# A change to a kernel

A Trainium2 kernel in raw Bass. Each change is traced through the code before it is run; then its result is given, and at the end why.

## The inputs

From the reference program:

~~~python
D_MODEL = 2048
BATCH = 1
SEQ = 256
DEPTH = 1
N_MEM = 256
BRANCH_W = 1024
N_BRANCH = 3
CHUNK = 128
SG_GROUPS = 8
SG_GROUP_W = BRANCH_W // SG_GROUPS
SSM_GROUP_W = 16
SSM_GROUPS = BRANCH_W // SSM_GROUP_W
SSM_STATE = 64
XA_HEADS = 4
XA_HEAD_DIM = BRANCH_W // XA_HEADS
N_IN = 7 * BRANCH_W + N_BRANCH * D_MODEL
EPS = 1e-6
DT_MIN = 1e-3
DT_MAX = 1e-1
EIG_CLIP = 1e-4
N_MIXERS = 2
GRID_W = 64
N_HEADS = 16
HEAD_DIM = D_MODEL // N_HEADS
WIN_H_MAX = 8
WIN_W = 16
CONV_WIDTH = 31
D_FF = 4 * D_MODEL
N_CONV_LAYERS = (DEPTH + N_MIXERS - 1) // N_MIXERS
N_NA_LAYERS = DEPTH // N_MIXERS
NORM_EPS = 1e-5
_drawn_inputs = setup_inputs
def setup_inputs(seed=0):
    out = dict(first_inputs(seed))
    for name, value in second_inputs(seed + 1).items():
        if name != "x":
            out[name + "_2"] = value
    return out
def setup_inputs(seed=0):
    import zlib
    import numpy as np
    out = dict(_drawn_inputs(seed))
    spreads = {}
    factors = {'mem_norm_g': 8.0,
     'sg_ln_g': 18.998,
     'sg_ln_b': 64.0,
     'ssm_a_re': 64.0,
     'ssm_a_im': 27.88,
     'ssm_log_dt': 28.112,
     'ssm_b_re': 38.296,
     'ssm_b_im': 38.296,
     'ssm_c_re': 37.992,
     'ssm_c_im': 38.536,
     'glu_w': 16.614,
     'glu_b': 64.0,
     'norm_mix_g_2': 6.061,
     'norm_ffn_g_2': 3.997,
     'final_norm_g_2': 7.809,
     'conv_b_pw1_2': 6.134,
     'conv_b_dw_2': 10.161,
     'conv_ln_g_2': 5.571,
     'conv_ln_b_2': 6.591,
     'conv_b_pw2_2': 4.078,
     'sg_b': 3.342}
    for name, (base, spread) in spreads.items():
        noise = np.random.default_rng([zlib.crc32(name.encode()), seed]).standard_normal(out[name].shape)
        drawn = base * np.exp(spread * noise) if base else spread * noise
        out[name] = __import__('jax').numpy.asarray(drawn.astype(out[name].dtype))
    for name, factor in factors.items():
        out[name] = (out[name] * factor).astype(out[name].dtype)
    return out
~~~

## The kernel

This version passes the check below. Parts that the changes do not touch are left out, as marked.

~~~python
import math
from contextlib import ExitStack
import numpy as np
import concourse.bass as bass
from concourse import mybir
F32 = mybir.dt.float32
F32R = mybir.dt.float32r
I32 = mybir.dt.int32
ALU = mybir.AluOpType
ACT = mybir.ActivationFunctionType
AX = mybir.AxisListType.X
T = 256
RAW, WN = 7, 4
CH = 1024
MAGIC = 12582912.0
C_OFF = {}
_n = 0
for _name, _w in (("pre", 16), ("memg", 16), ("post", 16), ("glub", 8), ("d", 8), ("mix", 16), ("ffn", 16),
                  ("fin", 16), ("bpw1", 32), ("bdw", 16), ("lng", 16), ("lnb", 16), ("bpw2", 16),
                  ("glng", 8), ("glnb", 8), ("wdw", 496), ("are", 32), ("aim", 32), ("ldt", 32), ("iota", 16)):
    C_OFF[_name] = (_n, _w)
    _n += _w
NCONST = _n
class Job:
    def __init__(self, stage, t, kind, name, idx, nch):
        self.stage, self.t, self.kind, self.name, self.idx, self.nch = stage, t, kind, name, idx, nch
        self.banks, self.before, self.members = [], [], ()
        self.end = self.half = self.comb = self.evac = self.col = self.grp = 0
NEAR_S5 = ("au", "ag", "g0", "b0", "xg", "g2", "b2", "g1", "glu")
def plan():
    steps, jobs = [], []
    counts = {"half": 0, "comb": 0, "evac": 0, "grp": 0}
    held = [None] * 4
    b = 0
    def group(*members):
        nonlocal b
        for j in members:
            nb = 3 if j.stage in NEAR_S5 else 4
# ... lines 39 to 57 left out
    def together(stage, name, members, per, kpc):
        nonlocal b
        lead = Job(stage, 0, "G", name, 0, 16 // kpc)
        lead.members, lead.kpc = members, kpc
        jobs.append(lead)
        for n, j in enumerate(members):
# ... lines 64 to 67 left out
            j.banks.append(bb)
            j.col = n % per * 256
            held[bb] = j
            if j.kind == "W":
                counts["comb"] += 1
                j.comb = counts["comb"]
            else:
                counts["evac"] += 1
                j.evac = counts["evac"]
            if n < len(members) - 1:
                counts["grp"] += 1
                j.grp = counts["grp"]
            jobs.append(j)
        for i in range(lead.nch):
            steps.append((lead, i))
        for j in members:
            j.end = len(steps)
    def one(stage, t, kind, name, idx, nch):
        group(Job(stage, t, kind, name, idx, nch))
    group(*[Job("bx", t, "W", "w_bx", t, 2) for t in range(4)])
    for t in range(4, 8):
# ... lines 89 to 139 left out
ON_PE = (4, 7, 10, 13, 14, 15)
ON_DVE = [t for t in range(16) if t not in ON_PE]
STEP, JOBS = plan()
NC = len(STEP)
ENDED = {}
# ... lines 145 to 147 left out
AT = {(j.stage, j.t): j for j in JOBS}
def end(stage, t):
    return AT[stage, t].end
def first(stage, t=0):
    return next(c for c in range(NC) if STEP[c][0] is AT[stage, t])
P1, P1_END = first("p1g"), end("cv", 15)
def ended(c, stage):
    return next((j for j in ENDED.get(c, ()) if j.stage == stage), None)
PLAIN = {c for c in range(NC) if STEP[c][0].kind == "C"}
ON_POOL = {c for c in range(4, 32, 2)} | set(range(P1, P1_END + 4)) - PLAIN
LOW_V, LOW_G, HIGH = {}, {}, {}
# ... lines 159 to 162 left out
RX = 5
MEM_SQ, MEM_R = 17, 23
MEM_N = 26
S5_SET, S5_SIN, S5_STEP = 50, 67, 5
BIAS = 36
S5 = 81
Q_ORDER = (3, 0, 1, 2)
LN_V, Z = 48, 55
ATT = 112
GELU, GELU_STEP = 168, 11
class Waits:
    def __init__(self, e):
        self.e, self.seen, self.n = e, {}, 0
    def wait_ge(self, sem, v):
        if self.seen.get(id(sem), 0) < v:
            self.e.wait_ge(sem, v)
            self.seen[id(sem)] = v
    def own(self):
        self.n += 1
        return 1
class HiLo:
    def __init__(self, both, n):
        self.hi, self.lo = both[:, 0:n, :], both[:, n:2 * n, :]
        self.both = both.rearrange("p (h n) t -> p h n t", h=2)
# ... lines 187 to 218 left out
        batch(c)
    while lanes or nxt < len(ON_DVE):
        batch("rest")
    return at
TAPS = taps_plan()
PIVOT = end("gt", 12) + 2
OUT, FFN = first("out"), first("up")
CENTRED = ((0, 4), (4, 4), (8, 4), (12, 2), (14, 2))
POST = end("out", 15)
LN2 = P1_END
def hybrid(nc, a, out):
    with ExitStack() as ctx:
        _build(nc, a, out, ctx)
def _build(nc, a, out, ctx):
    def sem(name):
        return ctx.enter_context(nc.semaphore(name))
    ctx.enter_context(nc.sbuf_tensor("arena", [128, 212800 // 4], F32))
    base = 16512
    def at(name, off, n, dt=F32):
        return nc.alloc_sbuf_tensor_at(name, [128, n], dt, offset=base + off)[:, :]
# ... lines 239 to 251 left out
    def tiles(name, off, n, dt=F32):
        return at(name, off, n * T, dt).rearrange("p (n t) -> p n t", t=T)
    def pair2(name, off):
        return at(name, off, 512).rearrange("p (r t) -> p r t", r=2)
    Hr = tiles("Hr", o_H, 32, F32R)
    Yr = tiles("Yr", o_YA, 48, F32R)
    Xf = tiles("Xf", o_X, 16)
    Mf = tiles("Mf", o_M, 16)
# ... lines 260 to 289 left out
    KT = tiles("KT", o_X + 8 * K1, 8)
# ... lines 291 to 294 left out
    upad = [at(f"upad{i}", o_F + 28 * K1 + i * 1152, 286) for i in range(4)]
# ... lines 296 to 299 left out
    extra = [at(f"extra{i}", o_F + (33 + i) * K1, T) for i in range(2)]
    keep = [at(f"keep{i}", o_F + 16 * K1 + i * K1, T) for i in range(4)]
    scrB = [at(f"scrB{i}", o_F + 20 * K1 + i * K1, T) for i in range(8)]
    dg = at("dg", o_F + 35 * K1, 512).rearrange("p (n t) -> p n t", n=4)
    unit = at("unit", o_F + 37 * K1, 128)
    bank = [ctx.enter_context(nc.psum_tensor(f"bank{i}", [128, 512], F32))[:, :] for i in range(8)]
# ... lines 306 to 313 left out
    h1 = HiLo(Hr, 16)
# ... lines 315 to 323 left out
    def cv(name, i=0):
        off = C_OFF[name][0] + i
        return cst[:, off:off + 1]
    def cvs(name):
        off, width = C_OFF[name]
        return cst[:, off:off + width]
    rr = cvs("ldt")
    def states(tt, q):
        return wn[q] if q < 2 else (wn_early if tt < 4 else wn_late)[q - 2]
    S5_BANK = (3, 4, 5, 6)
    def row(ap):
        return ap.rearrange("p (o t) -> p o t", o=1)
# ... lines 336 to 340 left out
    s_v, s_a, s_p = sem("s_v"), sem("s_a"), sem("s_p")
    s_hi, s_low_v, s_low_g, s_mm = sem("s_hi"), sem("s_low_v"), sem("s_low_g"), sem("s_mm")
    s_half, s_comb, s_evac = sem("s_half"), sem("s_comb"), sem("s_evac")
    s_sum, s_mean, s_eps, s_root, s_rstd = sem("s_sum"), sem("s_mean"), sem("s_eps"), sem("s_root"), sem("s_rstd")
# ... lines 345 to 357 left out
                                                            sem("s_vroot"), sem("s_vrstd"), sem("s_vn"))
    s_zmm, s_z, s_zu = sem("s_zmm"), sem("s_z"), sem("s_zu")
    s_sil, s_gm, s_gh, s_gl = sem("s_sil"), sem("s_gm"), sem("s_gh"), sem("s_gl")
    s_gate, s_mg, s_mgh, s_mgl = sem("s_gate"), sem("s_mg"), sem("s_mgh"), sem("s_mgl")
    s_sc, s_max, s_exp, s_soft, s_tr, s_pt, s_pv, s_o = (sem("s_sc"), sem("s_max"), sem("s_exp"), sem("s_soft"),
                                                         sem("s_tr"), sem("s_pt"), sem("s_pv"), sem("s_o"))
    s_psq, s_f0, s_fsq, s_xsq = sem("s_psq"), sem("s_f0"), sem("s_fsq"), sem("s_xsq")
    s_psum, s_fsum, s_xfp, s_xsum = sem("s_psum"), sem("s_fsum"), sem("s_xfp"), sem("s_xsum")
    s_mx, s_h1h, s_h1l = sem("s_mx"), sem("s_h1h"), sem("s_h1l")
    s_grp, s_unit, s_dg, s_wide = sem("s_grp"), sem("s_unit"), sem("s_dg"), sem("s_wide")
    s_wdw, s_hb, s_pad, s_conv = sem("s_wdw"), sem("s_hb"), sem("s_pad"), sem("s_conv")
    s_zero, s_fold = sem("s_zero"), sem("s_fold")
    s_away = [sem(f"s_away{i}") for i in range(6)]
    s_shift = [sem(f"s_shift{i}") for i in range(6)]
    s_piv, s_mA, s_ctr, s_lsq, s_lnm, s_m1 = (sem("s_piv"), sem("s_mA"), sem("s_ctr"), sem("s_lsq"), sem("s_lnm"),
                                              sem("s_m1"))
    s_lneps, s_lnroot, s_lns, s_lsil, s_cph, s_cpl = (sem("s_lneps"), sem("s_lnroot"), sem("s_lns"), sem("s_lsil"),
                                                      sem("s_cph"), sem("s_cpl"))
    s_h2h, s_h2l, s_fq, s_fqs = sem("s_h2h"), sem("s_h2l"), sem("s_fq"), sem("s_fqs")
    s_hm, s_hidh, s_hidl = sem("s_hm"), sem("s_hidh"), sem("s_hidl")
    s_oq, s_oqs, s_fin = sem("s_oq"), sem("s_oqs"), sem("s_fin")
    def kept(j):
        return None if j.kind == "C" else {"au": scr[2 * j.t % 4], "ag": scr[(2 * j.t + 1) % 4], "g0": scr[j.t % 4], "xg": scr[j.t % 4],
                "g2": scr[j.t % 2], "b2": scr[2 + j.t % 2], "g1": Xf[:, j.t % 16, :], "glu": scr[j.t % 4],
                "bg": scr[j.t % 4], "b1": scr[j.t % 4], "bx": uT[:, j.t % 8, :], "q": qT[:, j.t % 8, :],
                "k": KT[:, j.t % 8, :], "b0": Mf[:, j.t % 16, :], "out": scrB[j.t % 2], "a": scrB[2 * j.t % 8],
                "gt": scrB[(2 * j.t + 1) % 8], "up": scrB[j.t % 8]}[j.stage]
    def done(w, j):
        if j.grp:
            w.wait_ge(s_grp, j.grp)
        else:
            w.wait_ge(s_mm, j.end)
    def of(j):
        return bank[j.banks[0]][:, j.col:j.col + T]
    def slot(t):
        return bank[4 + t % 2][:, 0:T]
    def conv_done(w, ts):
        w.wait_ge(s_conv, sum(t <= max(ts) for t in ON_DVE))
        for t in ON_PE:
            if t in ts:
                w.wait_ge(s_evac, AT["cv", t].evac)
    def sync(e):
        w = Waits(e)
        def chunk(c):
            j, i = STEP[c]
            e.dma_start(raw[:, c % RAW, :], a[j.name][j.idx, i, :, :]).then_inc(s_raw[c % RAW], 16)
# ... lines 404 to 448 left out
        def low(c):
            if c not in ON_POOL:
                return
            w.wait_ge(s_hi, HIGH[c])
            if c >= P1 + 3:
                w.wait_ge(s_rstd, 4)
            e.tensor_tensor(wl[:, c % RAW, :], raw[:, c % RAW, :], wh[:, c % WN, :].bitcast(F32),
                            ALU.subtract).then_inc(s_low_g, 1)
# ... lines 457 to 460 left out
            def sides(r, j):
                return (tab[:, 0, r, k, :][:, :, None].broadcast_to((128, 16, 16)),
                        tab[:, 1, j, k, :][:, None, :].broadcast_to((128, 16, 16)))
# ... lines 464 to 497 left out
    def scalar(e):
        w = Waits(e)
        def high(c):
            if c in PLAIN:
                return
            w.wait_ge(s_raw[c % RAW], 16 * (c // RAW + 1))
            if c >= WN:
                w.wait_ge(s_mm, c - WN + 1)
            e.activation(wh[:, c % WN, :], raw[:, c % RAW, :], ACT.Copy).then_inc(s_hi, 1)
        def root(n, dst):
            w.wait_ge(s_eps, n)
            e.activation(dst, dst, ACT.Sqrt).then_inc(s_root, 1)
        def half(j, dst, **kw):
            w.wait_ge(s_mm, j.end)
            e.activation(dst, bank[j.banks[0]][:, T:2 * T], ACT.Copy, **kw).then_inc(s_half, 1)
        def gated(j, n, pair, **kw):
            s = kept(j)
            w.wait_ge(s_comb, j.comb)
            e.activation(s, s, ACT.Silu).then_inc(s_sil, 1)
            w.wait_ge(s_gm, n + 1)
            e.activation(pair.hi[:, j.t, :], s, ACT.Copy, **kw).then_inc(s_gh, 1)
# ... lines 519 to 685 left out
        def gelu(c):
# ... lines 687 to 697 left out
            elif i == 4:
                w.wait_ge(s_gy, t + 1)
                w.wait_ge(s_mm, end("b0", 15))
                e.activation(gp.hi[:, t, :], uT[:, t, :], ACT.Copy, scale=0.5).then_inc(s_gph, 1)
        def out_first(t):
            j = AT["out", t]
            w.wait_ge(s_comb, j.comb)
            if t >= 2:
                w.wait_ge(s_psum, t - 1)
            e.activation(scrB[2 + t % 2], kept(j), ACT.Square).then_inc(s_psq, 1)
            e.activation(F0[:, t, :], kept(j), ACT.Copy, scale=cv("post", t)).then_inc(s_f0, 1)
        def out_second(t):
            w.wait_ge(s_f0, t + 1)
            if t >= 2:
                w.wait_ge(s_fsum, t - 1)
            e.activation(scrB[4 + t % 2], F0[:, t, :], ACT.Square).then_inc(s_fsq, 1)
        def post(c):
            j = AT["out", 15]
            w.wait_ge(s_comb, j.comb)
            w.wait_ge(s_psum, 14)
            e.activation(scrB[3], kept(j), ACT.Square).then_inc(s_psq, 1)
            w.wait_ge(s_fsum, 14)
            e.activation(scrB[5], kept(j), ACT.Square, scale=cv("post", 15)).then_inc(s_fsq, 1)
            root(3, st[:, 0:2])
            e.activation(F0[:, 15, :], kept(j), ACT.Copy, scale=cv("post", 15)).then_inc(s_f0, 1)
            root(4, st[:, 4:6])
            e.preload_act_table(ACT.Tanh)
            for t in range(16):
                w.wait_ge(s_mx, t + 1)
                w.wait_ge(s_mm, c)
                e.activation(h1.hi[:, t, :], slot(t), ACT.Copy).then_inc(s_h1h, 1)
                if t == 1:
                    high(c + 3)
        def conv_squares(n):
            t0, nt = CENTRED[n]
            w.wait_ge(s_ctr, n + 1)
            e.activation(F1[:, t0:t0 + nt, :], Mf[:, t0:t0 + nt, :], ACT.Square).then_inc(s_lsq, 1)
        def norm_conv():
            e.preload_act_table(ACT.Sqrt)
            for n in range(2, 5):
                conv_squares(n)
            w.wait_ge(s_lnm, 1)
# ... lines 740 to 743 left out
            for t0 in range(0, 16, 2):
                w.wait_ge(s_lns, t0 // 2 + 1)
                for t in (t0, t0 + 1):
                    e.activation(Mf[:, t, :], Mf[:, t, :], ACT.Silu, scale=cv("lng", t),
                                 bias=cv("lnb", t)).then_inc(s_lsil, 1)
                w.wait_ge(s_lsil, t0 + 2)
                e.activation(cp.hi[:, t0:t0 + 2, :], Mf[:, t0:t0 + 2, :], ACT.Copy).then_inc(s_cph, 1)
        e.preload_act_table(ACT.Sqrt)
        for i in range(4):
            for t in range(4 * i, 4 * i + 4):
                w.wait_ge(s_cst0, 16)
                w.wait_ge(s_x[i], 16)
                e.activation(hp0.hi[:, t, :], Xf[:, t, :], ACT.Copy, scale=cv("pre", t)).then_inc(s_x0h, 1)
            if i < 3:
                high(i)
        for i in range(4):
            e.activation(sq0[:, 4 * i:4 * i + 4, :], Xf[:, 4 * i:4 * i + 4, :], ACT.Square).then_inc(s_xq, 1)
            if i == 1:
                high(3)
        w.wait_ge(s_cst, 16)
        for c in range(1, NC + 1):
            if c + 3 < NC and c != POST:
                high(c + 3)
            if c == RX:
                root(1, r_x)
            for j in ENDED.get(c, ()):
                evac(j)
            if RX + 2 <= c < RX + 10:
                u = 2 * (c - RX - 2)
                w.wait_ge(s_xn, u // 2 + 1)
                e.activation(hp.hi[:, u:u + 2, :], Xf[:, u:u + 2, :], ACT.Copy).then_inc(s_hh, 1)
            if MEM_SQ <= c < MEM_SQ + 4:
                i = c - MEM_SQ
                w.wait_ge(s_mem[i], 16)
                w.wait_ge(s_rstd, 1)
                e.activation(sq0[:, 4 * i:4 * i + 4, :], Mf[:, 4 * i:4 * i + 4, :], ACT.Square).then_inc(s_mq, 1)
            if c == MEM_R:
                root(2, r_mem)
            if MEM_N + 1 <= c < MEM_N + 9:
                u = 2 * (c - MEM_N - 1)
                w.wait_ge(s_mn, u // 2 + 1)
                w.wait_ge(s_mm, end("bx", 7))
                e.activation(mp.hi[:, u:u + 2, :], Mf[:, u:u + 2, :], ACT.Copy).then_inc(s_mh, 1)
            if c == S5_SIN:
                w.wait_ge(s_ang, 1)
# ... lines 789 to 827 left out
    def vector(e):
        w = Waits(e)
        def low(c):
            if c in ON_POOL or c in PLAIN:
                return
            w.wait_ge(s_hi, HIGH[c])
            e.tensor_tensor(wl[:, c % RAW, :], raw[:, c % RAW, :], wh[:, c % WN, :].bitcast(F32),
                            ALU.subtract).then_inc(s_low_v, 1)
        def tree():
            n = 16
            while n > 2:
                n //= 2
                e.tensor_tensor(sq0[:, 0:n, :], sq0[:, 0:n, :], sq0[:, n:2 * n, :], ALU.add).then_inc(s_v, w.own())
                w.wait_ge(s_v, w.n)
            e.tensor_tensor(sq0[:, 0:1, :], sq0[:, 0:1, :], sq0[:, 1:2, :], ALU.add).then_inc(s_sum, 1)
        def rstd(n, dst, eps):
            w.wait_ge(s_mean, n)
            e.tensor_scalar(dst, bank[7][:, 0:T], eps, None, ALU.add).then_inc(s_eps, 1)
            w.wait_ge(s_root, n)
            e.reciprocal(dst, dst).then_inc(s_rstd, 1)
        def scaled(i, buf, gname, r, s_scaled, s_high, pair, s_low):
            if i < 8:
                e.scalar_tensor_tensor(buf[:, 2 * i, :], buf[:, 2 * i, :], cv(gname, 2 * i), r, ALU.mult, ALU.mult)
                e.scalar_tensor_tensor(buf[:, 2 * i + 1, :], buf[:, 2 * i + 1, :], cv(gname, 2 * i + 1), r, ALU.mult,
                                       ALU.mult).then_inc(s_scaled, 1)
            if i >= 2:
                u = 2 * i - 4
                w.wait_ge(s_high, i - 1)
                e.tensor_tensor(pair.lo[:, u:u + 2, :], buf[:, u:u + 2, :], pair.hi[:, u:u + 2, :].bitcast(F32),
                                ALU.subtract).then_inc(s_low, 1)
        def add_half(j, dst):
            w.wait_ge(s_half, j.half)
            e.tensor_tensor(dst, dst, bank[j.banks[0]][:, 0:T], ALU.add).then_inc(s_comb, 1)
        def gated(j, n, other, pair, scale=None):
            s = kept(j)
            w.wait_ge(s_sil, n + 1)
            e.tensor_tensor(s, s, other, ALU.mult).then_inc(s_gm, 1)
            w.wait_ge(s_gh, n + 1)
            w.wait_ge(s_gm, n + 1)
            if scale is None:
                e.tensor_tensor(pair.lo[:, j.t, :], s, pair.hi[:, j.t, :].bitcast(F32), ALU.subtract).then_inc(s_gl, 1)
            else:
                e.scalar_tensor_tensor(pair.lo[:, j.t, :], s, scale, pair.hi[:, j.t, :].bitcast(F32), ALU.mult,
                                       ALU.subtract).then_inc(s_gl, 1)
        def evac(j):
# ... lines 873 to 901 left out
            elif j.stage in ("b2", "b1"):
# ... lines 903 to 909 left out
                w.wait_ge(s_mg, n - 16)
                e.tensor_tensor(Mf[:, t, :], Mf[:, t, :], kept(j), ALU.add).then_inc(s_mg, 1)
            elif j.stage == "xg":
                add_half(j, kept(j))
# ... lines 914 to 916 left out
            elif j.stage == "glu":
                add_half(j, kept(j))
                w.wait_ge(s_comb, j.comb)
                e.tensor_scalar(kept(j), kept(j), cv("glub", t), 0.5, ALU.add, ALU.mult).then_inc(s_glb, 1)
                w.wait_ge(s_glt, t + 1)
                w.wait_ge(s_gph, t + 1)
# ... lines 923 to 929 left out
            elif j.stage == "gt":
                if t == 0:
                    e.tensor_scalar(hb, cvs("bpw1")[:, 16:32], 0.5, None, ALU.mult).then_inc(s_hb, 1)
                taps(("before", j.end))
                w.wait_ge(s_evac, j.evac)
                if t in ON_PE:
                    w.wait_ge(s_zero, ON_PE.index(t) + 1)
                    pad = wide[ON_PE.index(t)]
                else:
                    d = ON_DVE.index(t)
                    pad = upad[d % 4]
                    if d < 4:
                        e.memset(pad, 0.0).then_inc(s_v, w.own())
                        w.wait_ge(s_v, w.n)
                    else:
                        w.wait_ge(s_conv, d - 3)
                e.scalar_tensor_tensor(pad[:, 15:271], kept(j), 1.0, kept(AT["a", t]), ALU.add,
                                       ALU.mult).then_inc(s_pad, 1)
            elif j.stage == "p2":
                w.wait_ge(s_mm, j.end)
                e.scalar_tensor_tensor(Xf[:, t, :], bk[:, 0:T], cv("bpw2", t), Xf[:, t, :], ALU.add,
                                       ALU.add).then_inc(s_v, w.own())
                w.wait_ge(s_v, w.n)
                e.tensor_tensor(Xf[:, t, :], Xf[:, t, :], bk[:, T:2 * T], ALU.add).then_inc(s_comb, 1)
                w.wait_ge(s_h2h, t + 1)
                w.wait_ge(s_comb, j.comb)
                e.scalar_tensor_tensor(h2.lo[:, t, :], Xf[:, t, :], cv("ffn", t), h2.hi[:, t, :].bitcast(F32), ALU.mult,
                                       ALU.subtract).then_inc(s_h2l, 1)
                w.wait_ge(s_fq, t + 1)
                if t == 0:
                    e.tensor_scalar(keep[0], scrB[0], 1.0, None, ALU.mult).then_inc(s_fqs, 1)
                else:
                    w.wait_ge(s_fqs, t)
                    e.tensor_tensor(keep[0], keep[0], scrB[t % 8], ALU.add).then_inc(s_fqs, 1)
            elif j.stage == "up":
                s = kept(j)
                add_half(j, s)
                w.wait_ge(s_comb, j.comb)
                w.wait_ge(s_rstd, 5)
                e.tensor_tensor(s, s, keep[1], ALU.mult).then_inc(s_v, w.own())
                w.wait_ge(s_v, w.n)
                e.scalar_tensor_tensor(s, s, 0.0, s, ALU.max, ALU.mult).then_inc(s_hm, 1)
                w.wait_ge(s_hidh, t + 1)
                w.wait_ge(s_hm, t + 1)
# ... lines 974 to 988 left out
        TWO_PI = 2 * math.pi
# ... lines 990 to 992 left out
        def reduce_angle(x, t):
            w.wait_ge(s_v, w.n)
            e.tensor_scalar(t, x, 1 / TWO_PI, MAGIC, ALU.mult, ALU.add).then_inc(s_v, w.own())
            w.wait_ge(s_v, w.n)
            e.tensor_scalar(t, t, -MAGIC, None, ALU.add).then_inc(s_v, w.own())
            yield
            for c in (c1, c2, c3):
                w.wait_ge(s_v, w.n)
                e.scalar_tensor_tensor(x, t, -c, x, ALU.mult, ALU.add).then_inc(s_v, w.own())
            yield
# ... lines 1003 to 1035 left out
        V = lambda i: sv[:, i, :]
# ... lines 1037 to 1148 left out
        def s5_out(t):
            w.wait_ge(s_cy, t + 1)
            e.scalar_tensor_tensor(uT[:, t, :], uT[:, t, :], cv("d", t), bank[6][:, 0:T], ALU.mult,
                                   ALU.add).then_inc(s_s5y, 1)
# ... lines 1153 to 1187 left out
        def bias_row(c):
            if c == BIAS:
                w.wait_ge(s_cst, 16)
                e.tensor_scalar(cvs("glnb"), cvs("glnb"), 2048.0, None, ALU.mult).then_inc(s_v, w.own())
                w.wait_ge(s_v, w.n)
            elif c in (BIAS + 2, BIAS + 4):
                h = (c - BIAS) // 2 - 1
                w.wait_ge(s_wsum, h + 1)
                w.wait_ge(s_sg, 32)
                for g in range(4 * h, 4 * h + 4):
                    e.scalar_tensor_tensor(sgb[:, g, :], bank[7][:, (g % 4) * 128:(g % 4) * 128 + 128], cv("glnb", g),
                                           sgb[:, g, :], ALU.mult, ALU.add).then_inc(s_bias, 1)
# ... lines 1200 to 1226 left out
        def out_first(t):
            w.wait_ge(s_psq, t + 1)
            if t == 0:
                e.tensor_scalar(keep[0], scrB[2], 1.0, None, ALU.mult).then_inc(s_psum, 1)
            else:
                w.wait_ge(s_psum, t)
                e.tensor_tensor(keep[0], keep[0], scrB[2 + t % 2], ALU.add).then_inc(s_psum, 1)
        def out_second(t):
            w.wait_ge(s_xa[t // 4], 16)
            w.wait_ge(s_f0, t + 1)
            if t >= 1:
                w.wait_ge(s_xfp, t)
            e.tensor_tensor(scrB[6], Xf[:, t, :], F0[:, t, :], ALU.mult).then_inc(s_v, w.own())
            w.wait_ge(s_v, w.n)
            if t == 0:
                e.tensor_scalar(keep[2], scrB[6], 1.0, None, ALU.mult).then_inc(s_xfp, 1)
            else:
                e.tensor_tensor(keep[2], keep[2], scrB[6], ALU.add).then_inc(s_xfp, 1)
            w.wait_ge(s_fsq, t + 1)
            if t == 0:
                e.tensor_scalar(extra[0], scrB[4], 1.0, None, ALU.mult).then_inc(s_fsum, 1)
            else:
                w.wait_ge(s_fsum, t)
                e.tensor_tensor(extra[0], extra[0], scrB[4 + t % 2], ALU.add).then_inc(s_fsum, 1)
        def across(v, n, s_done):
            e.tensor_tensor(dg[:, n:n + 2, :], ident[:, None, :].broadcast_to((128, 2, 128)),
                            v[:, :, None].broadcast_to((128, 2, 128)), ALU.mult).then_inc(s_done, 1)
        def post(c):
            j = AT["out", 15]
            p, ff, xf, xx = (bank[7][:, 2 * i:2 * i + 2] for i in range(4))
            r, a, r2 = st[:, 0:2], st[:, 2:4], st[:, 4:6]
            w.wait_ge(s_comb, j.comb)
            w.wait_ge(s_xfp, 15)
            w.wait_ge(s_xa[3], 16)
            e.scalar_tensor_tensor(scrB[6], kept(j), cv("post", 15), Xf[:, 15, :], ALU.mult,
                                   ALU.mult).then_inc(s_xfp, 1)
            w.wait_ge(s_mean, 4)
            e.tensor_scalar(r, p, 1e-6, None, ALU.add).then_inc(s_eps, 1)
            w.wait_ge(s_root, 3)
            e.reciprocal(r, r).then_inc(s_rstd, 1)
            w.wait_ge(s_rstd, 3)
            e.tensor_tensor(a, ff, r, ALU.mult).then_inc(s_v, w.own())
            w.wait_ge(s_unit, 1)
            across(r, 0, s_dg)
            w.wait_ge(s_v, w.n)
# ... lines 1272 to 1276 left out
            w.wait_ge(s_v, w.n)
            e.tensor_scalar(r2, a, 0.0, 1e-5, ALU.max, ALU.add).then_inc(s_eps, 1)
            half6 = bank[6][:, T:2 * T]
            def x1a(t):
                w.wait_ge(s_wide, 1)
                w.wait_ge(s_f0, t + 1)
                e.tensor_tensor(half6, F0[:, t, :], bank[6][:, 0:T], ALU.mult).then_inc(s_v, w.own())
            def x1(t):
                w.wait_ge(s_v, w.n)
                e.tensor_tensor(Xf[:, t, :], Xf[:, t, :], half6, ALU.add).then_inc(s_v, w.own())
            x1a(0)
            w.wait_ge(s_root, 4)
            e.reciprocal(r2, r2).then_inc(s_rstd, 1)
            w.wait_ge(s_rstd, 4)
            across(r2, 2, s_dg)
            x1(0)
            w.wait_ge(s_mgl, 16)
            for t in range(17):
                if t < 15:
                    w.wait_ge(s_v, w.n)
                    x1a(t + 1)
                if t < 16:
                    w.wait_ge(s_wide, 2)
                    if t >= 2:
                        w.wait_ge(s_h1l, t - 1)
                    w.wait_ge(s_v, w.n - (t < 15))
                    e.scalar_tensor_tensor(slot(t), Xf[:, t, :], cv("mix", t), bank[7][:, T:2 * T], ALU.mult,
                                           ALU.mult).then_inc(s_mx, 1)
                if t < 15:
                    x1(t + 1)
                if t >= 1:
                    w.wait_ge(s_mx, t)
                    w.wait_ge(s_h1h, t)
                    e.tensor_tensor(h1.lo[:, t - 1, :], slot(t - 1), h1.hi[:, t - 1, :].bitcast(F32),
                                    ALU.subtract).then_inc(s_h1l, 1)
        lane_at = {}
        def taps(c):
            for lane, d, j in TAPS.get(c, ()):
                t = ON_DVE[d]
                ac, pad = bank[4 + lane][:, 0:T], upad[d % 4]
                wj = cst[:, C_OFF["wdw"][0] + t * 31 + j:C_OFF["wdw"][0] + t * 31 + j + 1]
                if j == 0:
                    w.wait_ge(s_wdw, 1)
                    w.wait_ge(s_pad, t + 1)
                    if d >= 2:
                        w.wait_ge(s_conv, d - 1)
                    e.tensor_scalar(ac, pad[:, 0:T], wj, cv("bdw", t), ALU.mult, ALU.add).then_inc(s_v, w.own())
                    lane_at[lane] = w.n
                else:
                    w.wait_ge(s_v, lane_at[lane])
                    if j < 30:
                        e.scalar_tensor_tensor(ac, pad[:, j:j + T], wj, ac, ALU.mult, ALU.add).then_inc(s_v, w.own())
                        lane_at[lane] = w.n
                    else:
                        w.wait_ge(s_h1l, t + 1)
                        e.scalar_tensor_tensor(Mf[:, t, :], pad[:, j:j + T], wj, ac, ALU.mult,
                                               ALU.add).then_inc(s_conv, 1)
        def centre(n):
            t0, nt = CENTRED[n]
            m = Mf[:, t0:t0 + nt, :]
            w.wait_ge(s_mA, 1)
            conv_done(w, range(t0, t0 + nt))
            e.tensor_tensor(m, m, row(mA).broadcast_to((128, nt, T)), ALU.subtract).then_inc(s_ctr, 1)
        def norm_conv():
            taps("rest")
# ... lines 1342 to 1347 left out
            def less(t0):
                f = Mf[:, t0:t0 + 4, :]
                w.wait_ge(s_ctr, 5)
                w.wait_ge(s_lsq, 5)
                w.wait_ge(s_fold, 1)
                e.tensor_tensor(f, f, row(m1).broadcast_to((128, 4, T)), ALU.subtract).then_inc(s_v, w.own())
# ... lines 1354 to 1383 left out
        for c in range(1, NC + 1):
# ... lines 1385 to 1420 left out
            if GELU <= c < GELU + 8 * GELU_STEP:
                gelu(c)
            j = ended(c - 1, "b1")
            if j is not None:
                t = j.t
                w.wait_ge(s_mgh, t + 1)
                w.wait_ge(s_mg, 32 + t + 1)
                e.scalar_tensor_tensor(mgp.lo[:, t, :], Mf[:, t, :], 0.5, mgp.hi[:, t, :].bitcast(F32), ALU.mult,
                                       ALU.subtract).then_inc(s_mgl, 1)
            if ended(c - 2, "out") and c <= POST:
                out_second(ended(c - 2, "out").t)
            if ended(c - 1, "out") and c <= POST:
                out_first(ended(c - 1, "out").t)
            if OUT + 8 <= c < OUT + 24:
                t = c - OUT - 8
                w.wait_ge(s_xsq, t + 1)
                if t == 0:
                    e.tensor_scalar(extra[1], scrB[7], 1.0, None, ALU.mult).then_inc(s_xsum, 1)
                else:
                    w.wait_ge(s_xsum, t)
                    e.tensor_tensor(extra[1], extra[1], scrB[7], ALU.add).then_inc(s_xsum, 1)
            if c == POST:
                post(c)
# ... lines 1444 to 1448 left out
            if c == PIVOT + 4:
                w.wait_ge(s_ctr, 2)
                w.wait_ge(s_mx, 16)
                e.tensor_tensor(fold[0], Mf[:, 0:4, :], Mf[:, 4:8, :], ALU.add).then_inc(s_fold, 1)
            if c == PIVOT + 5:
                w.wait_ge(s_lsq, 2)
# ... lines 1455 to 1465 left out
    def tensor(e):
        w = Waits(e)
        ACTS = {"bx": (hp0, s_x0l, 1, 0), "q": (hp, s_hl, 2, 0), "av": (hp, s_hl, 2, 0), "k": (mp, s_ml, 2, 0),
# ... lines 1469 to 1473 left out
        def chunk(c):
# ... lines 1475 to 1507 left out
            else:
                dst = bank[j.banks[0]]
                for kk in range(8):
                    k = 8 * i + kk
                    w.wait_ge(s_act, n0 + k // per + 1)
                    lh = wh[:, s, kk * 128:kk * 128 + 128]
                    ll = wl[:, r, kk * 128:kk * 128 + 128]
# ... lines 1515 to 1524 left out
        def chunk_for_all(lead, i, s, r, pair, s_act, per):
            n = len(lead.members)
            for kk in range(lead.kpc):
                k = lead.kpc * i + kk
                w.wait_ge(s_act, k // per + 1)
                for m, j in enumerate(lead.members):
                    if k == 0:
                        for before in j.before:
                            if before is not None and before.kind == "W":
                                w.wait_ge(s_comb, before.comb)
                            elif before is not None:
                                w.wait_ge(s_evac, before.evac)
                    o = (kk * n + m) * 128
                    lh, ll = wh[:, s, o:o + 128], wl[:, r, o:o + 128]
                    a, z = k == 0 and j.col == 0, k == 15
                    e.matmul(of(j), lh, pair.hi[:, k, :], start=a, stop=False, skip_group_check=True)
                    e.matmul(of(j), lh, pair.lo[:, k, :], start=False, stop=False, skip_group_check=True)
                    ins = e.matmul(of(j), ll, pair.hi[:, k, :], start=False, stop=z, skip_group_check=True)
                    if z and j.grp:
                        ins.then_inc(s_grp, 1)
            return ins
        def stats(src, col, first_part=False):
            for h in range(2):
                ins = e.matmul(bank[7][:, col + h:col + h + 1], src[:, h * 128:h * 128 + 128], ones[:, 0:1],
                               start=first_part and h == 0, stop=False, skip_group_check=True)
            return ins
        def mean(src):
            w.wait_ge(s_ones, 1)
            e.matmul(bank[7][:, 0:T], ones, src, start=True, stop=True).then_inc(s_mean, 1)
        def bu(tt):
            w.wait_ge(s_u, tt + 1)
            w.wait_ge(s_bc, 64)
            w.wait_ge(s_evac, AT["v", 1].evac)
            w.wait_ge(s_m, 4 * tt)
            w.wait_ge(s_s5y, tt - 1)
            for r in range(2):
                for q in range(4):
                    ins = e.matmul(bank[S5_BANK[q]][:, r * T:(r + 1) * T], Bs[32 * q:32 * q + 32, r, tt, :],
                                   uT[32 * q:32 * q + 32, tt, :], start=True, stop=True)
            ins.then_inc(s_bu, 1)
        def cy(tt):
            w.wait_ge(s_n4, 4 * tt + 4)
            w.wait_ge(s_s5, 1)
            w.wait_ge(s_m, min(4 * tt + 5, 32))
            for r in range(2):
                for q in range(4):
                    ins = e.matmul(bank[6][32 * q:32 * q + 32, 0:T], Cs[:, r, 4 * tt + q, :], states(tt, q)[:, r, :],
                                   start=r == 0, stop=r == 1)
            ins.then_inc(s_cy, 1)
# ... lines 1574 to 1602 left out
        def taps(c, j):
            w.wait_ge(s_raw[c % RAW], 16 * (c // RAW + 1))
            w.wait_ge(s_shift[j.idx], 64)
            for m in range(8):
                for g in range(4):
                    n = 32 * (8 * g + m)
                    ins = e.matmul(bank[j.banks[0]][32 * g:32 * g + 32, 0:T], raw[:, c % RAW, n:n + 32],
                                   shifted[j.idx][:, g, 4 * m:4 * m + T], start=m == 0, stop=m == 7)
            ins.then_inc(s_mm, 1)
        def sum_of(bk, src, ts, first_part=False, last_part=False):
            for t in ts:
                ins = e.matmul(bank[bk][:, 0:T], ones, src[:, t, :], start=first_part and t == ts[0],
                               stop=last_part and t == ts[-1])
            return ins
# ... lines 1617 to 1633 left out
        for c in range(NC):
# ... lines 1635 to 1641 left out
            if c in (BIAS + 1, BIAS + 3):
# ... lines 1643 to 1645 left out
                if h == 1:
                    w.wait_ge(s_bias, 4)
                e.matmul(bank[7], ones, sgw[:, 4 * h:4 * h + 4, :], start=True, stop=True).then_inc(s_wsum, 1)
            if Z <= c < Z + 8 and (c - Z) % 2 == 0:
                i = (c - Z) // 2
# ... lines 1651 to 1662 left out
            if S5 <= c < S5 + 32 * S5_STEP:
                n, i = divmod(c - S5, S5_STEP)
                if i == 0 and n % 4 == 0:
                    bu(n // 4)
                if i == 4 and n % 4 == 0 and n >= 4:
                    cy(n // 4 - 1)
            if c == S5 + 32 * S5_STEP + 3:
                cy(7)
            if c == POST:
                w.wait_ge(s_psum, 15)
                stats(keep[0], 0, first_part=True)
                w.wait_ge(s_xsum, 16)
                stats(extra[1], 6)
                w.wait_ge(s_fsum, 15)
                stats(extra[0], 2)
                w.wait_ge(s_xfp, 15)
                stats(keep[2], 4)
                w.wait_ge(s_psq, 16)
                stats(scrB[3], 0).then_inc(s_mean, 1)
                w.wait_ge(s_xfp, 16)
                stats(scrB[6], 4)
                w.wait_ge(s_fsq, 16)
                stats(scrB[5], 2).then_inc(s_mean, 1)
                w.wait_ge(s_unit, 1)
                w.wait_ge(s_s5y, 8)
                w.wait_ge(s_dg, 1)
                e.matmul(bank[6][:, 0:T], unit, dg[:, 0:2, :], start=True, stop=True).then_inc(s_wide, 1)
                w.wait_ge(s_eps, 4)
                w.wait_ge(s_dg, 2)
                e.matmul(bank[7][:, T:2 * T], unit, dg[:, 2:4, :], start=True, stop=True).then_inc(s_wide, 1)
            if c == PIVOT:
                conv_done(w, range(8))
                w.wait_ge(s_eps, 4)
                sum_of(7, Mf, range(8), first_part=True, last_part=True).then_inc(s_piv, 1)
            if c == LN2:
                norm_conv()
# ... lines 1699 to 1708 left out
        def _(e):
            sync(e)
        @block.gpsimd
        def _(e):
            gpsimd(e)
        @block.scalar
        def _(e):
            scalar(e)
        @block.vector
        def _(e):
            vector(e)
        @block.tensor
        def _(e):
            tensor(e)
def kernel(**x):
# ... lines 1724 to 1726 left out
    def cols(v):
        return np.asarray(v).reshape(-1, 128).T
    def tilesT(w):
        k, n = w.shape
        return np.ascontiguousarray(w.reshape(k // 1024, 8, 128, n // 128, 128).transpose(3, 0, 2, 1, 4)
                                    .reshape(n // 128, k // 1024, 128, 1024))
    def tilesM(w):
        k, n = w.shape
        return np.ascontiguousarray(w.reshape(k // 256, 2, 128, n // 512, 512).transpose(3, 0, 2, 1, 4)
                                    .reshape(n // 512, k // 256, 128, 1024))
    def actT(v):
        return np.ascontiguousarray(v[0].reshape(256, 16, 128).transpose(2, 1, 0))
# ... lines 1739 to 1751 left out
    BT = np.zeros((128, 2, 8, 128), f)
    CT = np.zeros((128, 2, 32, 32), f)
# ... lines 1754 to 1760 left out
    CV = np.zeros((6, 1, 4, 32, 4, 8, 32), f)
# ... lines 1762 to 1784 left out
    aps = {k: nc.dram_tensor(f"in_{k}", v.shape, mybir.dt.from_np(v.dtype), kind="ExternalInput").ap()
           for k, v in arrays.items()}
    aps["padded"] = nc.dram_tensor("padded", (6, 128, 288), F32).ap()
    out = nc.dram_tensor("out_y", (128, 16, 256), F32, kind="ExternalOutput").ap()
# ... lines 1789 to 1793 left out
~~~

## The check

Each version is built for the chip and then run in the instruction-level simulator with its race detector on. The run must end, and the outputs must be finite and agree with the reference within bounds. A version can fail by a data race, a semaphore race, a deadlock, NaN or inf, wrong values, a read of memory that it has not written, or a refusal by the build. The simulator fills memory that was never written with NaN and refuses most reads of bytes that still belong to an earlier tile.

## Change 1, to the kernel above

~~~diff
--- before.py
+++ after.py
@@ -225,6 +225,7 @@
 OUT, FFN = first("out"), first("up")
 CENTRED = ((0, 4), (4, 4), (8, 4), (12, 2), (14, 2))
 POST = end("out", 15)
+HIGH_POST = range(POST + 3, POST + 16)
 LN2 = P1_END
 def hybrid(nc, a, out):
     with ExitStack() as ctx:
@@ -364,7 +365,7 @@
     s_psq, s_f0, s_fsq, s_xsq = sem("s_psq"), sem("s_f0"), sem("s_fsq"), sem("s_xsq")
     s_psum, s_fsum, s_xfp, s_xsum = sem("s_psum"), sem("s_fsum"), sem("s_xfp"), sem("s_xsum")
     s_mx, s_h1h, s_h1l = sem("s_mx"), sem("s_h1h"), sem("s_h1l")
-    s_grp, s_unit, s_dg, s_wide = sem("s_grp"), sem("s_unit"), sem("s_dg"), sem("s_wide")
+    s_grp, s_unit, s_dg, s_wide, s_xf15 = sem("s_grp"), sem("s_unit"), sem("s_dg"), sem("s_wide"), sem("s_xf15")
     s_wdw, s_hb, s_pad, s_conv = sem("s_wdw"), sem("s_hb"), sem("s_pad"), sem("s_conv")
     s_zero, s_fold = sem("s_zero"), sem("s_fold")
     s_away = [sem(f"s_away{i}") for i in range(6)]
@@ -726,8 +727,8 @@
                 w.wait_ge(s_mx, t + 1)
                 w.wait_ge(s_mm, c)
                 e.activation(h1.hi[:, t, :], slot(t), ACT.Copy).then_inc(s_h1h, 1)
-                if t == 1:
-                    high(c + 3)
+                if t == 1 or 3 <= t < 15:
+                    high(c + max(t, 2) + 1)
         def conv_squares(n):
             t0, nt = CENTRED[n]
             w.wait_ge(s_ctr, n + 1)
@@ -762,12 +763,15 @@
                 high(3)
         w.wait_ge(s_cst, 16)
         for c in range(1, NC + 1):
-            if c + 3 < NC and c != POST:
-                high(c + 3)
             if c == RX:
                 root(1, r_x)
-            for j in ENDED.get(c, ()):
-                evac(j)
+            if len(ENDED.get(c, ())) > 1:
+                for j in ENDED[c]:
+                    evac(j)
+            if c + 3 < NC and c + 3 not in HIGH_POST:
+                high(c + 3)
+            if len(ENDED.get(c, ())) == 1:
+                evac(ENDED[c][0])
             if RX + 2 <= c < RX + 10:
                 u = 2 * (c - RX - 2)
                 w.wait_ge(s_xn, u // 2 + 1)
@@ -939,7 +943,6 @@
                     d = ON_DVE.index(t)
                     pad = upad[d % 4]
                     if d < 4:
-                        e.memset(pad, 0.0).then_inc(s_v, w.own())
                         w.wait_ge(s_v, w.n)
                     else:
                         w.wait_ge(s_conv, d - 3)
@@ -1256,10 +1259,11 @@
             p, ff, xf, xx = (bank[7][:, 2 * i:2 * i + 2] for i in range(4))
             r, a, r2 = st[:, 0:2], st[:, 2:4], st[:, 4:6]
             w.wait_ge(s_comb, j.comb)
-            w.wait_ge(s_xfp, 15)
+            w.wait_ge(s_mgl, 16)
             w.wait_ge(s_xa[3], 16)
-            e.scalar_tensor_tensor(scrB[6], kept(j), cv("post", 15), Xf[:, 15, :], ALU.mult,
-                                   ALU.mult).then_inc(s_xfp, 1)
+            e.scalar_tensor_tensor(Mf[:, 0, :], kept(j), cv("post", 15), Xf[:, 15, :], ALU.mult,
+                                   ALU.mult).then_inc(s_xf15, 1)
+            out_second(14)
             w.wait_ge(s_mean, 4)
             e.tensor_scalar(r, p, 1e-6, None, ALU.add).then_inc(s_eps, 1)
             w.wait_ge(s_root, 3)
@@ -1284,31 +1288,28 @@
             def x1(t):
                 w.wait_ge(s_v, w.n)
                 e.tensor_tensor(Xf[:, t, :], Xf[:, t, :], half6, ALU.add).then_inc(s_v, w.own())
-            x1a(0)
             w.wait_ge(s_root, 4)
             e.reciprocal(r2, r2).then_inc(s_rstd, 1)
             w.wait_ge(s_rstd, 4)
             across(r2, 2, s_dg)
+            x1a(0)
             x1(0)
-            w.wait_ge(s_mgl, 16)
-            for t in range(17):
+            for t in range(16):
+                w.wait_ge(s_wide, 2)
+                if t >= 2:
+                    w.wait_ge(s_h1l, t - 1)
+                w.wait_ge(s_v, w.n)
+                e.scalar_tensor_tensor(slot(t), Xf[:, t, :], cv("mix", t), bank[7][:, T:2 * T], ALU.mult,
+                                       ALU.mult).then_inc(s_mx, 1)
                 if t < 15:
-                    w.wait_ge(s_v, w.n)
                     x1a(t + 1)
-                if t < 16:
-                    w.wait_ge(s_wide, 2)
-                    if t >= 2:
-                        w.wait_ge(s_h1l, t - 1)
-                    w.wait_ge(s_v, w.n - (t < 15))
-                    e.scalar_tensor_tensor(slot(t), Xf[:, t, :], cv("mix", t), bank[7][:, T:2 * T], ALU.mult,
-                                           ALU.mult).then_inc(s_mx, 1)
-                if t < 15:
                     x1(t + 1)
-                if t >= 1:
-                    w.wait_ge(s_mx, t)
-                    w.wait_ge(s_h1h, t)
-                    e.tensor_tensor(h1.lo[:, t - 1, :], slot(t - 1), h1.hi[:, t - 1, :].bitcast(F32),
-                                    ALU.subtract).then_inc(s_h1l, 1)
+                w.wait_ge(s_mx, t + 1)
+                w.wait_ge(s_h1h, t + 1)
+                e.tensor_tensor(h1.lo[:, t, :], slot(t), h1.hi[:, t, :].bitcast(F32),
+                                ALU.subtract).then_inc(s_h1l, 1)
+            for i in range(4):
+                e.memset(upad[i], 0.0).then_inc(s_v, w.own())
         lane_at = {}
         def taps(c):
             for lane, d, j in TAPS.get(c, ()):
@@ -1427,7 +1428,7 @@
                 w.wait_ge(s_mg, 32 + t + 1)
                 e.scalar_tensor_tensor(mgp.lo[:, t, :], Mf[:, t, :], 0.5, mgp.hi[:, t, :].bitcast(F32), ALU.mult,
                                        ALU.subtract).then_inc(s_mgl, 1)
-            if ended(c - 2, "out") and c <= POST:
+            if ended(c - 2, "out") and c < POST:
                 out_second(ended(c - 2, "out").t)
             if ended(c - 1, "out") and c <= POST:
                 out_first(ended(c - 1, "out").t)
@@ -1669,20 +1670,20 @@
             if c == S5 + 32 * S5_STEP + 3:
                 cy(7)
             if c == POST:
+                w.wait_ge(s_xsum, 16)
+                stats(extra[1], 6, first_part=True)
                 w.wait_ge(s_psum, 15)
-                stats(keep[0], 0, first_part=True)
-                w.wait_ge(s_xsum, 16)
-                stats(extra[1], 6)
-                w.wait_ge(s_fsum, 15)
-                stats(extra[0], 2)
+                stats(keep[0], 0)
+                w.wait_ge(s_xf15, 1)
+                stats(Mf[:, 0, :], 4)
+                w.wait_ge(s_psq, 16)
+                stats(scrB[3], 0).then_inc(s_mean, 1)
+                w.wait_ge(s_fsq, 16)
+                stats(scrB[5], 2)
                 w.wait_ge(s_xfp, 15)
                 stats(keep[2], 4)
-                w.wait_ge(s_psq, 16)
-                stats(scrB[3], 0).then_inc(s_mean, 1)
-                w.wait_ge(s_xfp, 16)
-                stats(scrB[6], 4)
-                w.wait_ge(s_fsq, 16)
-                stats(scrB[5], 2).then_inc(s_mean, 1)
+                w.wait_ge(s_fsum, 15)
+                stats(extra[0], 2).then_inc(s_mean, 1)
                 w.wait_ge(s_unit, 1)
                 w.wait_ge(s_s5y, 8)
                 w.wait_ge(s_dg, 1)
~~~

### Trace

1. The hunks in order.
 - `HIGH_POST` is the chunk range POST+3..POST+15.
 - Semaphore `s_xf15` is new.
 - Scalar `post` casts more weight chunks.
 - The scalar main loop moves `high(c + 3)` after `root(1, r_x)`, and after the evacuations where several jobs end together.
 - The `upad` memset leaves `evac` of `gt`.
 - Vector `post` writes the tile-15 product to `Mf[:, 0, :]` instead of `scrB[6]` and calls `out_second(14)`.
 - `x1a(0)` moves after `across(r2, 2, ...)`, the 17-trip loop becomes 16 trips, and four memsets of `upad` follow it.
 - The vector loop's `out_second` guard becomes `c < POST`.
 - The PE's statistics in bank 7 are reordered.

2. Is each chunk cast once and in order? The main loop at c = POST-1 does `high(POST+2)`. In `post`, t = 1 gives c+2+1 = POST+3, t = 2 gives none, t = 3 gives POST+4, t = 8 gives POST+9 and t = 14 gives POST+15. That is 13 chunks, the same as `HIGH_POST`. The main loop skips them at c = POST..POST+12 and resumes at c = POST+13 with POST+16. The order still ascends, so the counts `HIGH[c]` keep their meaning.

3. Can a cast inside `post` block the chain? `high(POST+t+1)` waits for `s_mm` ≥ POST+t-2, so chunk POST+t-3 must be finished. If the p1 group uses one k tile per chunk, that chunk needs `s_h1l` ≥ t-2. Vector raises that count once `s_h1h` reaches t-2, and scalar has issued t+1 of those copies. For t = 14 this needs chunk POST+11 and h1 tile 11, which are available. With more k tiles per chunk, chunk POST+t-3 would need later tiles. The `together` body's call is left out, but 16 chunks of one k tile agree with the range of casts. The pool's gate for these chunks is `s_rstd` ≥ 4, which vector passes before its loop. The sync body is left out.

4. Does `root(1, r_x)` before `high(8)` close a cycle at c = 5? Root needs `s_eps` 1, which needs a mean and squares from the start. Chunk 8 is even and in `range(4, 32, 2)`, so its low part belongs to the pool. Vector does not stop on `s_hi` for chunk 8 before its epsilon step.

5. Where several jobs end together, scalar now evacuates before casting chunk c+3. Could vector's evacuation wait on that cast? For the p1 groups the low parts are on the pool, since `ON_POOL` covers P1 to P1_END+3 except plain ones, so vector's `low` returns at once. The pads reuse `upad[d % 4]` after `s_conv` d-3, and those taps are vector's own work. The PE casts for c..c+2 were issued earlier. For t in `ON_PE`, `s_zero` comes from the pool, whose body is left out; the printed scalar lines show no wait on such a pad. No cycle appears in the printed lines.

6. `out_second(14)`: each `out` tile would take two chunks for 16 k tiles, so out 14 ends at POST-2, exactly the call that `c < POST` drops at c = POST. It now runs once, in `post`. It waits for `s_xfp` 14, `s_f0` 15 and `s_fsq` 15, then raises `s_xfp` and `s_fsum` to 15. Of the sums, scalar `post` waits for only `s_fsum` 14 and `s_psum` 14, and scalar raises `s_fsq` 15 in its own `out_second(14)` before `post`, so there is no loop back. PE waits for `s_xfp` 15 and `s_fsum` 15, and both are met. No printed line waits for `s_xfp` 16 any more.

7. Is `Mf[:, 0, :]` free? `w.wait_ge(s_mgl, 16)` follows vector's last reads, and each `mgl` follows `s_mgh`, the scalar read. PE reads the tile after `s_xf15` 1. Its next writer is the tap with j = 30, on vector, after `w.wait_ge(s_mean, 4)`. The PE increment to 4 is on a later matmul than the `Mf` statistics, and the Trainium skill's TensorE page states that matmuls complete in program order. Could `F0` share these bytes? Its placement is left out; `keep` starting at `o_F + 16 * K1` fits a 16-tile `F0` at `o_F`, and that is not provable here. The tile is fp32 in SBUF, legal for both engines.

8. Bank 7 flags. `stats(extra[1], 6, first_part=True)` starts once, at column 6. By the skill's PSUM page this clears the written-bits of the whole bank, so column 7 overwrites, and columns 0, 1, 4, 5, 2 and 3 overwrite first and accumulate second. Each pair gets all its parts: 0 from `keep[0]` and `scrB[3]`, 4 from `Mf` and `keep[2]`, 2 from `scrB[5]` and `extra[0]`. The increment to 4 is on the last matmul, and vector reads only after 4, so no engine reads the bank during a write. `s_xsum` 16 is a vector increment late in the `out` phase, so earlier vector reads of the bank precede it.

9. The rewritten vector loop. `x1a(0)` waits for `s_wide` 1, writes bank 6 upper, and `x1(0)` waits for it. Trip 0: `w.wait_ge(s_v, w.n)` covers `Xf` tile 0. `x1a(1)` then overwrites `half6` after `x1(0)` has finished reading it. `x1(1)` waits, then `s_h1h` 1 and the low part. Trip 7 writes bank 5 after `s_h1l` 6 and after `s_h1h` 7 from trip 6, so scalar has left the slots. Trip 15 skips the next sum and ends with `s_h1l` 16. While scalar reads slot t, vector touches bank 6 only. Each op has one PSUM tensor input.

10. Does scalar's wait chain match? `s_h1h` t+1 needs `s_mx` t+1, issued in the same trip, plus the casts of step 3, which need lower tiles only. It closes.

11. The four memsets. `upad` spans o_F+28K to 4×1152 bytes further, o_F+32.5K if K1 is 1024 bytes. `scrB` ends at 28K and `extra` starts at 33K, so the live statistics are clear of it. The first `gt` evacuation waits for `w.wait_ge(s_v, w.n)`, which includes the memsets. Pads with d < 4 are zeroed once, as each was before. Other aliases of that range would lie in lines left out.

12. The riskiest new access is the product in `Mf[:, 0, :]`, closed by `w.wait_ge(s_mgl, 16)` and `w.wait_ge(s_xf15, 1)`; next is the earlier casting, closed by the tile arithmetic of step 3. What remains is hidden placement and the hidden pool and sync order. The forecast is a pass.

Verdict before the run: it passes the check (chance of passing: 77 in 100).

### Result

The version failed with a data race.

~~~text
PsumBankConflict: PSUM bank conflict (core 0): Activation READ(bank2) and the earlier PE WRITE(bank2) both use PSUM bank 2, partitions 0-31, and nothing orders them: the earlier instruction is PE instruction #5698 and engine Activation is only synchronized with PE instructions through #5695.
Prior Instruction I-17031 :  PE Matmult out=[dt.float32@bank2_set+256:[[512, 128], [1, 256]]] in=[dt.float32r@Hr_52_set+3840:[[8192, 128], [1, 256]], dt.float32r@wl_50_set+128:[[7168, 128], [1, 128]]] start_tensor_calc=False stop_tensor_calc=True tile_size=(128, 128) tile_position=(0, 0)  update:S[s_grp]++1
Current Instruction I-3935 : ACT Activation wait:S[s_rstd]>=4 out=[dt.float32@scrB0_121_set:[[256, 128], [1, 256]]] in=[dt.float32@bank2_set:[[512, 128], [1, 256]], dt.float32@cst_56_set+112:[[832, 128], [1, 1]], 1, 0] func=ActivationFunctionType.Identity  update:S[s_evac]++1
~~~

## Trying a fix

ACT #I-3935 reads bank 2, columns 0-255, adds the bias at `cst` 112, which is `bpw1` tile 0, and writes `scrB0`: the evacuation of `a` 0. PE #5698 writes columns 256-511 of bank 2 and raises `s_grp`: its bank-mate, likely `gt` 0. Each member ends with three matmuls, so #5695 is the last of `a` 0, which ACT likely awaited through `done`. Before the change, `high(c + 3)` ran first and its wait for `s_mm` >= c covered the whole group. The change puts group evacuations first and loses that cover; step 5 sought only cycles. The repair must make `done` wait for the last member in the same bank, by `s_grp`, or by `s_mm` where that member has none. Doing it there covers every caller and keeps the early evacuation.

~~~diff
--- before.py
+++ after.py
@@ -385,4 +385,5 @@
                 "gt": scrB[(2 * j.t + 1) % 8], "up": scrB[j.t % 8]}[j.stage]
     def done(w, j):
+        j = [m for m in JOBS if m.end == j.end and m.banks[0] == j.banks[0]][-1]
         if j.grp:
             w.wait_ge(s_grp, j.grp)
~~~

Members join `JOBS` in matmul order, and a lead keeps end 0, so the filter finds the last writer of the bank. Both halves then wait for it. PE needs no evacuation to finish that chunk, whose casts were issued earlier, so no cycle should arise. No count or space changes. The risks are an evacuation in a left-out line that does not use `done`, and a second ordering once supplied by the cast's `s_mm` wait, such as reuse of `scrB`. Chance of passing: 76 in 100.

The patched version passed the check.

The pass confirms that waiting for the last member of the bank in `done` removes the reported conflict; the patched version was not run on a chip. It cures the fault without surplus order and keeps the early group evacuation, giving up only the overlap of one member's evacuation with its bank-mate's matmuls. That the hidden evacuations call `done` was a guess, since their lines are left out; the pass bears it out for the reported read.

## Why change 1 failed

The deciding rule, from the Trainium skill's PSUM page, is that different columns of one bank and quadrant still collide. What protected these lines before the change was a wait that belonged to the next cast and not to the evacuation. A chip can be harmed: `PSUM_COLLISION`, with wrong reads (not run).

The trace in hindsight. Step 5 went wrong. It quoted the move ("Where several jobs end together, scalar now evacuates before casting chunk c+3") but asked only whether a cycle arises. It never listed the wait that had stood before the evacuations: `w.wait_ge(s_mm, c - WN + 1)` in `high`.

The printed code gave the warning: `w.wait_ge(s_grp, j.grp)` in `done`, `ins.then_inc(s_grp, 1)` for each member but the last, and `of(j)` slicing one bank by `j.col`. Steps 8 and 9 looked at engines sharing a bank only for the statistics and the slots of `post`. Step 12 ranked the `Mf` product and the earlier casting as riskiest; the faulty order was in neither. The counts in steps 2 and 3 (13 chunks, `s_mm` ≥ POST+t-2) hold on recount.

To carry over. When a change moves a PSUM evacuation ahead of another instruction on the same engine, list the waits that instruction carried. Check that the waits still ahead of the evacuation cover every earlier PE write to the same bank and quadrants, not only to its own columns.
